# A change to a kernel

A Trainium2 kernel in raw Bass. Each change is traced through the code before it is run; then its result is given, and at the end why.

## The inputs

From the reference program:

~~~python
D_MODEL = 1024
BATCH = 1
SEQ = 512
DEPTH = 4
DEC_BATCH = 8
DEC_SEQ = 1
PAST_LEN = 512
PAGE_SIZE = 128
N_MIXERS = 3
N_RET_LAYERS = (DEPTH + 2) // 3
N_POOL_LAYERS = (DEPTH + 1) // 3
N_DSA_LAYERS = DEPTH // 3
RET_HEADS = 4
RET_KEY_DIM = D_MODEL // RET_HEADS
RET_VAL_DIM = 2 * RET_KEY_DIM
RET_CHUNK = 128
RET_IN = 2 * RET_HEADS * RET_KEY_DIM + 2 * RET_HEADS * RET_VAL_DIM
POOL_WINDOWS = (2, 4, 8, 16)
POOL_GROUP_DIM = D_MODEL // len(POOL_WINDOWS)
POOL_HIST = max(POOL_WINDOWS) - 1
ATTN_HEADS = 8
ATTN_HEAD_DIM = D_MODEL // ATTN_HEADS
IDX_HEADS = 4
IDX_DIM = 64
IDX_SCALE = (IDX_HEADS ** -0.5) * (IDX_DIM ** -0.5)
TOPK_MAX = 256
DSA_Q_BLOCK = 16
DSA_IN = 3 * D_MODEL + IDX_HEADS * IDX_DIM + IDX_DIM + IDX_HEADS
FFN_DIM = -(-8 * D_MODEL // (3 * 256)) * 256
ROPE_THETA = 10000.0
LN_EPS = 1e-5
DEEPNORM_ALPHA = (2.0 * DEPTH) ** 0.25
DEEPNORM_BETA = (8.0 * DEPTH) ** -0.25
kernel_name = "hybrid_retention_pool_dsa_decoder_step"
def setup_inputs(seed: int = 0) -> dict:
    key = jax.random.key(seed)
    ks = jax.random.split(key, 24)
    n_pages = PAST_LEN // PAGE_SIZE
    n_used = DEC_BATCH * n_pages
    n_phys = n_used + (n_used + 3) // 4
    def nrm(k, shape, scale):
        return jax.random.normal(k, shape, F32) * scale
    hv = RET_HEADS * RET_VAL_DIM
    return {
        "x_prompt": nrm(ks[0], (BATCH, SEQ, D_MODEL), 1.0),
        "x_sample": nrm(ks[1], (DEC_BATCH, DEC_SEQ, D_MODEL), 1.0),
        "state_ret": nrm(ks[2], (N_RET_LAYERS, DEC_BATCH, RET_HEADS, RET_KEY_DIM, RET_VAL_DIM), 0.5),
        "state_pool": nrm(ks[3], (N_POOL_LAYERS, DEC_BATCH, POOL_HIST, D_MODEL), 1.0),
        "cache_k": nrm(ks[4], (N_DSA_LAYERS, n_phys, PAGE_SIZE, ATTN_HEADS, ATTN_HEAD_DIM), 1.0),
        "cache_v": nrm(ks[5], (N_DSA_LAYERS, n_phys, PAGE_SIZE, ATTN_HEADS, ATTN_HEAD_DIM), 1.0),
        "cache_kidx": nrm(ks[6], (N_DSA_LAYERS, n_phys, PAGE_SIZE, IDX_DIM), 1.0),
        "page_table": jax.random.permutation(ks[7], n_phys)[:n_used].reshape(DEC_BATCH, n_pages).astype(jnp.int32),
        "ret_w_in": nrm(ks[8], (N_RET_LAYERS, D_MODEL, RET_IN), D_MODEL ** -0.5),
        "ret_norm_g": 1.0 + nrm(ks[9], (N_RET_LAYERS, hv), 0.02),
        "ret_w_out": nrm(ks[10], (N_RET_LAYERS, hv, D_MODEL), hv ** -0.5 * DEEPNORM_BETA),
        "pool_w_grp": nrm(ks[11], (N_POOL_LAYERS, len(POOL_WINDOWS), POOL_GROUP_DIM, POOL_GROUP_DIM),
                          POOL_GROUP_DIM ** -0.5 * DEEPNORM_BETA),
        "pool_scale": 1.0 + nrm(ks[12], (N_POOL_LAYERS, D_MODEL), 0.02),
        "dsa_w_in": nrm(ks[13], (N_DSA_LAYERS, D_MODEL, DSA_IN), D_MODEL ** -0.5),
        "dsa_w_out": nrm(ks[14], (N_DSA_LAYERS, D_MODEL, D_MODEL), D_MODEL ** -0.5 * DEEPNORM_BETA),
        "ffn_w_in": nrm(ks[15], (DEPTH, D_MODEL, 2 * FFN_DIM), D_MODEL ** -0.5),
        "ffn_w_out": nrm(ks[16], (DEPTH, FFN_DIM, D_MODEL), FFN_DIM ** -0.5 * DEEPNORM_BETA),
        "ln_g": 1.0 + nrm(ks[17], (DEPTH, 2, D_MODEL), 0.02),
        "ln_b": nrm(ks[18], (DEPTH, 2, D_MODEL), 0.02),
    }
def setup_inputs(seed=0):
    import zlib
    import numpy as np
    out = dict(_drawn_inputs(seed))
    spreads = {}
    factors = {'ret_norm_g': 8.0, 'pool_scale': 8.0}
    for name, (base, spread) in spreads.items():
        noise = np.random.default_rng([zlib.crc32(name.encode()), seed]).standard_normal(out[name].shape)
        drawn = base * np.exp(spread * noise) if base else spread * noise
        out[name] = __import__('jax').numpy.asarray(drawn.astype(out[name].dtype))
    for name, factor in factors.items():
        out[name] = (out[name] * factor).astype(out[name].dtype)
    return out
~~~

## The kernel

This version passes the check below. Parts that the changes do not touch are left out, as marked.

~~~python
from contextlib import ExitStack
import numpy as np
import concourse.bass as bass
from concourse import mybir
P = 128
D = 1024
DC = D // P
SEQ = 512
NB = 8
T = SEQ + NB
HALF = T // 2
QT = SEQ // P
# ... lines 13 to 15 left out
RH, RK, RV = 4, 256, 512
# ... lines 17 to 19 left out
AH, AD = 8, 128
IH, ID = 4, 64
# ... lines 22 to 30 left out
ASCALE = float(AD) ** -0.5
# ... lines 32 to 38 left out
U32 = mybir.dt.uint32
# ... lines 40 to 60 left out
PER = {
# ... lines 62 to 75 left out
    "kv": dict(d_raw=4, rot=2, d_rope=6, qa_h=2, qa_l=2, k_hi=2, k_lo=2, ks_cp=4, kk_tp=2, vv_tp=2, kn_cp=4, vn_cp=4,
               vv_hi=2, vv_lo=2, kv_out=128, s_mm=8, s_sc=8, nmx=8, p_exp=8, p_rc=8, p_n=8, p_tp=8, p_hi=8, p_lo=8,
               pv=2, o_hi=2, o_lo=2),
# ... lines 79 to 103 left out
class Marks:
# ... lines 105 to 110 left out
        for stage, passes, units in STAGES:
# ... lines 112 to 120 left out
    def here(self, stage, i=0):
        per, first = self.per(stage), self.first[stage]
        def at(name, k):
            name = SHARED.get(name, name)
            return self.sem[name], i * per.get(name, 0) + (first[name] + k)
        return at
# ... lines 127 to 130 left out
    def slot(self, stage, i, k):
# ... lines 132 to 162 left out
SC_AT = [0, 0, 2 * P, 5 * P]
BIAS_AT = [0, P, 3 * P, 6 * P]
# ... lines 165 to 178 left out
def trunk(nc, A, O):
    with ExitStack() as ctx:
        marks = Marks(nc, ctx)
        S = marks.sem
        V, C, G, M = nc.vector, nc.scalar, nc.gpsimd, nc.tensor
# ... lines 184 to 186 left out
        x_h = sb("x_h", [P, DC, T], F32R)
        x_l = sb("x_l", [P, DC, T], F32R)
# ... lines 189 to 202 left out
        ps = ctx.enter_context(nc.psum_tensor("ps", [P, 8, 512], F32))
        def view(buf, start, a, b):
            return buf[:, start:start + a * b].rearrange("p (a b) -> p a b", a=a)
# ... lines 206 to 235 left out
        d_raw, d_f, d_t = view(wf, 0, 2, T), view(wf, 1040, 2, T), wf[:, 2080:2600]
        rl = view(wf, 2600, 2, SEQ)
        kn, vn = view(wf, 2600, QT, P), view(wf, 3112, QT, P)
        pe_ = view(wf, 3624, 2, SEQ)
        dtab, itab = view(wf, 6240, 2, T), view(wf, 7280, 2, T)
        bias, sc = wf[:, 8320:9600], wf[:, 9600:10752]
        rotm, roti, causal = wf[:, 10752:10880], wf[:, 10880:11008], wf[:, 11008:11136]
        kvs = wf[:, 11136:11392].rearrange("p (w d) -> p w d", w=2)
        qs_d, ks_d, vs_d = (wf[:, 11392 + 64 * n:11456 + 64 * n].rearrange("p (h b) -> p h b", h=AH) for n in range(3))
        qi_h, qi_l = view(rr, 8320, 2, T), view(rr, 9360, 2, T)
        ki_h, ki_l = rr[:, 10400:10920], rr[:, 10920:11440]
        q_h, q_l = view(rr, 0, AH, T), view(rr, AH * T, AH, T)
        qa_h, qa_l, ka_h, ka_l = (rr[:, 8320 + n * T:8840 + n * T] for n in range(4))
        va_h, va_l = view(rr, 10400, QT, P), view(rr, 10912, QT, P)
        p_h, p_l = view(rr, 11424, 2, SEQ), view(rr, 12448, 2, SEQ)
        o_h, o_l = q_h, q_l
# ... lines 252 to 255 left out
        dmx, dnm, dsm, drc = (tiny[:, 32 + 4 * n:36 + 4 * n] for n in range(4))
# ... lines 257 to 265 left out
        idx_u, row, part = (wf[0:NB, 4660 + P * n:4660 + P * (n + 1)] for n in range(3))
        far, far_new, rows = wf[0:NB, 5044:5172], wf[0:NB, 5172:5173], wf[:, 5174:5182]
# ... lines 268 to 276 left out
        def halves(ap):
            return ap.rearrange("p (h t) -> p h t", h=2)
# ... lines 279 to 334 left out
        def split_hi(act, stage, i, k):
            n, m = slot_of(stage, i, k), columns(stage, i, k)
            if kind_of(stage) == "ret":
                turn = (marks.unit(stage, i, k) // 4 + 1) * 16
            else:
                turn = (i * (marks.where[stage][1] // 4) + ((marks.unit0[stage] + k) // 4 + 1)) * 16
            act.wait_ge(S[f"w_in{n}"], turn)
            C.activation(whole(stage, k, w_h[:, n % 2, 0:m]), landed(stage, k, n, m), ACT.Copy).then_inc(S["w_hi"], 1)
        def split_lo(dve, stage, i, k):
# ... lines 344 to 348 left out
        def split_next(which, eng, stage, i, k):
            then = marks.next_unit(stage, i, k, 2)
            if then:
                if which is split_hi:
                    eng.wait_ge(*unit_mark("mm", stage, i, k))
                which(eng, *then)
        def multiply(pe, stage, i, k, rhs_h, rhs_l, cs, part=None):
            n = slot_of(stage, i, k)
            part = part or range(cs)
            if part[0] == 0:
                pe.wait_ge(*unit_mark("w_lo", stage, i, k))
            wh = w_h[:, n % 2, :].rearrange("p (c n) -> p c n", n=P)
            wl = w_l[:, n % 2, :].rearrange("p (c n) -> p c n", n=P)
            for c in part:
                for lhs, rhs, term in ((wh, rhs_h, 0), (wh, rhs_l, 1), (wl, rhs_h, 2)):
                    for b, cols in enumerate(prompt_halves()):
                        mm = M.matmul(ps[:, 2 * (n % 2) + b, 0:HALF], lhs[:, c, :], rhs[:, c, cols],
                                      start=(c == 0 and term == 0), stop=(c == cs - 1 and term == 2))
            if part[-1] == cs - 1:
                mm.then_inc(S["mm"], 1)
        def multiply_half(pe, stage, i, k, rhs_h, rhs_l, cs, b):
# ... lines 370 to 373 left out
            cols = prompt_halves()[b]
# ... lines 375 to 405 left out
        def three(out, lhs_h, lhs_l, rhs_h, rhs_l, start=True, stop=True):
            M.matmul(out, lhs_h, rhs_h, start=start, stop=False)
            M.matmul(out, lhs_h, rhs_l, start=False, stop=False)
            return M.matmul(out, lhs_l, rhs_h, start=False, stop=stop)
        def apart(eng):
            eng.wait_ge(S["tiny_c"], 2)
        def carry(eng):
            eng.sem_inc(S["carried"], 1)
# ... lines 414 to 456 left out
        def _(pool):
# ... lines 458 to 460 left out
            def ret(stage):
# ... lines 462 to 464 left out
                def head(ap, i, b=None):
# ... lines 466 to 548 left out
            def kv_out(stage, n):
                past = marks.here("past" + stage[2:])
                for i in range(n):
                    at = marks.here(stage, i)
                    for q in range(2):
# ... lines 554 to 557 left out
                        for w, (name, src, few) in enumerate((("kn_cp", kn, 6), ("vn_cp", vn, 7))):
                            pool.wait_ge(*at(name, 2 * q + 2))
                            cols = bass.ds(i * (2 * AD) + q * AD, AD)
# ... lines 561 to 613 left out
        def _(act):
# ... lines 615 to 625 left out
            def ret(stage):
# ... lines 627 to 630 left out
                def before_gates(i):
# ... lines 632 to 637 left out
                    def raw_qk(n):
                        if i:
                            act.wait_ge(*marks.here(stage, i - 1)("ot", n + 1))
                        C.activation(halves(raw[:, n]), acc[slot_of(stage, i, n) % 2], ACT.Copy,
                                     scale=1.0 if n < 2 else RK ** -0.5).then_inc(S["raw_qk"], 1)
# ... lines 643 to 650 left out
                    def kn_hi(t):
                        act.wait_ge(*at("kt", t // 2 + 1))
                        C.activation(kn_h[:, t], ps[:, 4 + t // 2, (t % 2) * RK:(t % 2 + 1) * RK], ACT.Copy,
                                     scale=hc(i, t, t + 1)).then_inc(S["kn_hi"], 1)
# ... lines 655 to 669 left out
                    def gate_hi(i, t):
                        act.wait_ge(*marks.here(stage, i)("gate_m", t + 1))
                        cols = slice(t * P, (t + 1) * P) if t < QT else slice(SEQ, T)
# ... lines 673 to 779 left out
            def d_copy(at, k, stage, i, unit, slot):
                act.wait_ge(*unit_mark("mm", stage, i, unit))
                C.activation(halves(d_raw[:, slot]), acc[unit % 2], ACT.Copy).then_inc(S["d_raw"], 1)
# ... lines 783 to 803 left out
            def queries(stage):
                at = marks.here(stage)
                def point(n):
# ... lines 807 to 812 left out
                    elif n == 3:
                        act.wait_ge(*at("ki_w", 1))
                        C.activation(wcol, ps[0:32, 6, 301:302], ACT.Copy, scale=float(D)).then_inc(S["wcol"], 1)
                        C.activation(rel[:, PAST:PAST + 1], ps[0:32, 6, 300:301], ACT.Relu, scale=float(D)
# ... lines 817 to 823 left out
                        C.activation(rel[:, 0:PAST], ps[0:32, 6, :], ACT.Relu).then_inc(S["rel"], 1)
                    elif n == 15:
                        act.wait_ge(*at("sc_mm", 1))
                        C.activation(scs[:, 0:PAST], ps[0:NB, 7, :], ACT.Copy).then_inc(S["sc_cp"], 1)
                        C.activation(scs[:, PAST:PAST + 1], ps[0:NB, 6, 0:1], ACT.Copy).then_inc(S["sc_cp"], 1)
                for k in range(8):
                    act.wait_ge(*at("d_rope", 3 * (k - 2) + 3))
                    d_copy(at, k, stage, 0, k, k % 2)
                    split_next(split_hi, act, stage, 0, k)
                    point(2 * k)
                    act.wait_ge(*at("d_rope", 3 * k + 3))
# ... lines 835 to 875 stand in the diff
                C.activation(sm[:, 0:TOPK], ps[0:64, 4, 0:TOPK], ACT.Copy).then_inc(S["b64"], 1)
                C.activation(sm[:, TOPK:TOPK + 1], ps[0:64, 7, 303:304], ACT.Copy).then_inc(S["b64"], 1)
                act.wait_ge(*at("smx", 2))
                C.activation(sm, sm, ACT.Exp, bias=smc[:, 1:2], scale=ASCALE, accum_out=smc[:, 2:3]).then_inc(S["sm_e"], 1)
                act.wait_ge(*at("osum", 2))
                C.activation(o_h[:, :, SEQ:T], osum.rearrange("p b h -> p h b"), ACT.Copy).then_inc(S["o_hi"], 1)
            def p_hi(at, m, t):
                w = (t + 1) * P
                act.wait_ge(*at("p_tp", m + 1))
                C.activation(p_h[:, t % 2, 0:w], ps[:, 4 + t, 0:w], ACT.Copy).then_inc(S["p_hi"], 1)
            def up(stage, n):
                for i in passes(act, n):
                    at = marks.here(stage, i)
                    for q in range(2):
                        act.wait_ge(*unit_mark("mm", stage, i, 2 * q))
                        C.activation(halves(sil[:, q]), acc[0], ACT.Silu).then_inc(S["sil"], 1)
                        split_next(split_hi, act, stage, i, 2 * q)
                        split_next(split_hi, act, stage, i, 2 * q + 1)
# ... lines 894 to 904 left out
            def norm(stage, which):
# ... lines 906 to 908 left out
                for c in range(DC):
                    act.wait_ge(*at("ln_e", c + 1))
                    col = which * DC + c
                    def affine(to):
                        return C.activation(to[:, c, :], ln_e[:, c], ACT.Identity, scale=lncol[:, 0, col:col + 1],
                                            bias=lncol[:, 1, col:col + 1])
# ... lines 915 to 955 left out
        def _(dve):
# ... lines 957 to 986 left out
            def ret(stage):
# ... lines 988 to 990 left out
                def before_gates(i):
# ... lines 992 to 1014 left out
                    def v_lo(n):
                        dve.wait_ge(*at("v_hi", n + 1))
                        if n < VC:
                            cols = slice(n * P, (n + 1) * P)
# ... lines 1019 to 1057 left out
                    def gate(i, t):
# ... lines 1059 to 1061 left out
                        cols, n = (slice(t * P, (t + 1) * P), P) if t < QT else (slice(SEQ, T), NB)
                        V.tensor_tensor(sg[:, :, cols], view(ps[:, OT_BANK[t]], 0, VC, n), sg[:, :, cols], ALU.mult
                                        ).then_inc(S["gate_m"], 1)
                    def gate_lo(i, t):
                        dve.wait_ge(*marks.here(stage, i)("gate_hi", t + 1))
                        cols = slice(t * P, (t + 1) * P) if t < QT else slice(SEQ, T)
# ... lines 1068 to 1190 left out
            def pooling(stage):
# ... lines 1192 to 1210 left out
                for g, w in enumerate(WINDOWS):
# ... lines 1212 to 1214 left out
                    for l in range(g + 1):
                        to, sh, n = win[l % 2], 2 ** l, done[0]
# ... lines 1217 to 1224 left out
                    win_op(n, lambda: V.scalar_tensor_tensor(dd[:, :, 16:SEQ], last[:, :, 16:SEQ], 1.0 / w,
                                                             xs[:, :, 16:SEQ], ALU.mult, ALU.subtract))
                    win_op(0, lambda: V.tensor_tensor(dd[:, :, 0:16], last[:, :, 0:16], table, ALU.mult))
                    dve.wait_ge(*at("pl_hist", 2))
                    past = ps[:, 6 + g // 2, (g % 2) * 240:(g % 2) * 240 + 240].rearrange("p (c b t) -> p c b t", c=2, b=NB)
                    for c in range(2):
                        win_op(0, lambda: V.tensor_reduce(dd[:, c, SEQ:T], past[:, c, :, HIST - w + 1:HIST], AX.X, ALU.add))
                    n = done[0]
                    win_op(n, lambda: V.tensor_tensor(dd[:, :, 0:16], dd[:, :, 0:16], xs[:, :, 0:16], ALU.subtract))
                    win_op(0, lambda: V.tensor_tensor(dd[:, :, SEQ:T], dd[:, :, SEQ:T], xd, ALU.add))
                    n = done[0]
                    win_op(n, lambda: V.scalar_tensor_tensor(dd[:, :, SEQ:T], dd[:, :, SEQ:T], 1.0 / w, xd, ALU.mult,
                                                             ALU.subtract))
                    assert done[0] == POOL_OPS[g], done
                    dve.wait_ge(*at("d_hi", g + 1))
                    V.tensor_tensor(d_l[:, 2 * g:2 * g + 2], dd, d_h[:, 2 * g:2 * g + 2].bitcast(F32), ALU.subtract
                                    ).then_inc(S["d_lo"], 1)
# ... lines 1242 to 1251 stand in the diff
            def index(stage):
                at = marks.here(stage)
                dve.wait_ge(*at("tab_in", 80))
                for k in range(4):
                    split_next(split_lo, dve, stage, 0, k)
                    if k < 3:
                        d_rotate(at, k, itab, k % 2, k % 2)
                        dve.wait_ge(*at("d_rope", 3 * k + 3))
                        keep = qi_d[:, k] if k < 2 else ki_d
                        V.tensor_copy(keep, d_f[:, k % 2, SEQ:T]).then_inc(S["sv_i"], 1)
                        dve.wait_ge(*at("d_hi", k + 1))
                        hi, lo = (qi_h[:, k, :], qi_l[:, k, :]) if k < 2 else (ki_h, ki_l)
                        V.tensor_tensor(lo, d_f[:, k % 2], hi.bitcast(F32), ALU.subtract).then_inc(S["d_lo"], 1)
                dve.wait_ge(*at("ki_cp", 4))
                for n in range(12):
                    t, h = n // 4 + 1, n % 4
                    w, to, ev = (t + 1) * P, SC_AT[t], (t - 1) * 5 + h
# ... lines 1269 to 1272 left out
                    else:
                        dve.wait_ge(*at("sc", ev))
                        V.scalar_tensor_tensor(sc[:, to:to + w], rl[:, n % 2, 0:w], wi[:, t, h:h + 1], sc[:, to:to + w],
                                               ALU.mult, ALU.add).then_inc(S["sc"], 1)
# ... lines 1277 to 1280 left out
            def queries(stage):
# ... lines 1282 to 1314 left out
                for k in range(8):
# ... lines 1316 to 1321 left out
                    V.tensor_tensor(q_l[:, k], d_f[:, k % 2], q_h[:, k].bitcast(F32), ALU.subtract).then_inc(S["q_lo"], 1)
                    for r in range(6):
                        pick(6 * k + r)
                V.tensor_copy(bias[:, 0:P], causal).then_inc(S["bias"], 1)
                dve.wait_ge(*at("pick", 96))
                for t in range(1, QT):
                    w = (t + 1) * P
                    V.tensor_scalar(bias[:, BIAS_AT[t]:BIAS_AT[t] + w], sc[:, SC_AT[t]:SC_AT[t] + w], 0.5 * GONE, -BIG,
                                    ALU.is_gt, ALU.mult).then_inc(S["bias"], 1)
                dve.wait_ge(*at("bias", 4))
            def attend(stage, n):
                dve.wait_ge(*marks.here(stage)("kv_out", 0))
                late = marks.here("past" + stage[2:])
                dve.wait_ge(*late("sc_cp", 0))
                def select(op):
                    r = op // 3
                    if op % 3 == 0:
                        if r:
                            dve.wait_ge(*late("sp_pick", op))
                        V.max(mx8[0:NB], scs).then_inc(S["sp_pick"], 1)
                    elif op % 3 == 1:
                        dve.wait_ge(*late("sp_pick", op))
                        V.max_index(idx_u[:, 8 * r:8 * r + 8].bitcast(U32), mx8[0:NB], scs).then_inc(S["sp_pick"], 1)
                    else:
                        dve.wait_ge(*late("sp_pick", op))
                        V.match_replace(scs, mx8[0:NB], scs, GONE).then_inc(S["sp_pick"], 1)
                def find_rows():
                    dve.wait_ge(*late("sp_pick", 3 * ROUNDS))
                    V.tensor_copy(part, idx_u.bitcast(U32)).then_inc(S["row"], 1)
                    V.tensor_scalar(far_new, scs[:, PAST:PAST + 1], 0.5 * GONE, -BIG, ALU.is_gt, ALU.mult
                                    ).then_inc(S["row"], 1)
                    dve.wait_ge(*late("row", 1))
                    V.tensor_scalar(far, part, float(PAST), -BIG, ALU.is_ge, ALU.mult).then_inc(S["row"], 1)
                    V.tensor_scalar(row, part, float(PAST - 1), base[:, 0:1], ALU.min, ALU.add).then_inc(S["row"], 1)
                    for j in range(1, PAGES):
                        dve.wait_ge(*late("row", 2 * j + 2))
                        V.tensor_scalar(idx_u, part, float(j * P), base[:, j:j + 1], ALU.is_ge, ALU.mult
# ... lines 1359 to 1412 stand in the diff
                                ks_d.rearrange("p h b -> p b h"), ALU.mult).then_inc(S["pr"], 1)
                V.memset(pz, 0.0).then_inc(S["pz"], 1)
                for b in range(NB):
                    dve.wait_ge(*at(f"kp_in{b}", 16))
                    dve.wait_ge(*at("qc", b + 1))
                    keys = picked[b].rearrange("p (a n) -> p a n", a=2)
                    V.tensor_tensor(keys, keys, ps[:, 2 * (b % 2):2 * (b % 2) + 2, :], ALU.mult).then_inc(S["kmm"], 1)
                    dve.wait_ge(*at("kmm", b + 1))
                    V.tensor_reduce(sp_[:, b * AH:(b + 1) * AH], picked[b].rearrange("p (h d) -> p h d", h=AH), AX.X, ALU.add
                                    ).then_inc(S["kr_v"], 1)
                dve.wait_ge(*at("s64", 1))
                dve.wait_ge(*at("b64", 2))
                V.tensor_tensor(sm[:, 0:TOPK], ps[0:64, 6, 0:TOPK], sm[:, 0:TOPK], ALU.add).then_inc(S["sm"], 1)
                V.scalar_tensor_tensor(sm[:, TOPK:TOPK + 1], ps[0:64, 7, 0:1], float(D), sm[:, TOPK:TOPK + 1],
                                       ALU.mult, ALU.add).then_inc(S["sm"], 1)
# ... lines 1428 to 1430 left out
                V.tensor_scalar(smc[:, 1:2], smc[:, 0:1], -ASCALE, None, ALU.mult).then_inc(S["smx"], 1)
                dve.wait_ge(*at("sm_e", 1))
                V.reciprocal(smc[:, 3:4], smc[:, 2:3]).then_inc(S["sm_n"], 1)
                dve.wait_ge(*at("sm_n", 1))
                V.tensor_scalar(sm, sm, smc[:, 3:4], None, ALU.mult).then_inc(S["sm_n"], 1)
                dve.wait_ge(*at("sm_n", 2))
                V.tensor_scalar(dg, ident[0:64, 0:64], sm[:, TOPK:TOPK + 1], None, ALU.mult).then_inc(S["dg"], 1)
# ... lines 1438 to 1441 left out
                V.scalar_tensor_tensor(osum, view(ps[:, 7], 64, NB, AH), float(D), vs_d.rearrange("p h b -> p b h"),
                                       ALU.mult, ALU.mult).then_inc(S["osum"], 1)
# ... lines 1444 to 1456 left out
            def p_lo(at, m, t):
                w = (t + 1) * P
                dve.wait_ge(*at("p_hi", m + 1))
                V.tensor_tensor(p_l[:, t % 2, 0:w], ps[:, 4 + t, 0:w], p_h[:, t % 2, 0:w].bitcast(F32), ALU.subtract
                                ).then_inc(S["p_lo"], 1)
# ... lines 1462 to 1546 left out
        def _(pe):
            def turn(out, src, n):
                return M.transpose(out, src, ident[0:n, 0:n])
# ... lines 1550 to 1559 left out
            def ret(stage):
# ... lines 1561 to 1587 left out
                for i in range(RH):
# ... lines 1589 to 1625 left out
                    def turn_outputs(i, t, free):
# ... lines 1627 to 1630 left out
                        for c in range(VC):
                            if t < QT:
                                mm = turn(ps[:, OT_BANK[t], c * P:(c + 1) * P], normed(t)[:, c * P:(c + 1) * P], P)
                            else:
                                rows = ident[0:36, 0:64].rearrange("p (j g) -> p g j", j=2)[:, 0:NB // 2]
                                mm = M.matmul(ps[:, OT_BANK[t], c * NB:(c + 1) * NB], normed(t)[0:36, c * P:(c + 1) * P],
                                              rows, start=True, stop=True)
# ... lines 1638 to 1736 left out
            def pooling(stage):
# ... lines 1738 to 1745 left out
                for c in range(DC):
                    mm = turn(ps[:, 6 + c // 4, (c % 4) * n:(c % 4 + 1) * n], hist[0:n, c * P:(c + 1) * P], n)
                    if c % 4 == 3:
                        mm.then_inc(S["pl_hist"], 1)
                for g in range(4):
                    pe.wait_ge(*unit_mark("w_lo", stage, 0, g))
                    pe.wait_ge(*at("d_lo", g + 1))
                    pe.wait_ge(*(at("y_sc", 2 * g) if g else at("z_add", 0)))
                    slot = slot_of(stage, 0, g) % 2
                    wh, wl = (w[:, slot, 0:512].rearrange("p (c n) -> p c n", c=2) for w in (w_h, w_l))
                    for m in range(2):
                        for b, cols in enumerate(prompt_halves()):
                            for c in range(2):
                                to = slice(m * P, (m + 1) * P)
# ... lines 1760 to 1768 stand in the diff
                pe.wait_ge(*at("z_add", 0))
                multiply_first(pe, stage, x_h, x_l)
                pe.wait_ge(*at("tab_in", 80))
                for k in range(4):
                    if k >= 2:
                        pe.wait_ge(*at("d_raw", k - 1))
                        multiply(pe, stage, 0, k, x_h, x_l, DC)
                    if k < 3:
                        pe.wait_ge(*at("d_raw", k + 1))
                        if k:
                            pe.wait_ge(*at("d_rope", 3 * k))
                        rotate(at, k, roti, k % 2)
                pe.wait_ge(*at("d_rope", 9))
                pe.wait_ge(*at("d_raw", 4))
                for t in range(QT):
                    turn(ps[:, 6, t * P:(t + 1) * P], d_raw[:, 1, t * P:(t + 1) * P], P)
                    turn(ps[:, 7, P + t * ID:P + (t + 1) * ID], d_f[0:ID, 0, t * P:(t + 1) * P], ID)
                turn(ps[0:NB, 7, 0:P], d_raw[:, 1, SEQ:T], P)
                turn(ps[0:NB, 7, 384:448], d_f[0:ID, 0, SEQ:T], ID).then_inc(S["wi_tp"], 1)
                pe.wait_ge(*at("d_lo", 3))
                for n in range(12):
                    t, h = n // 4 + 1, n % 4
                    rows, tile = slice(ID * (h % 2), ID * (h % 2) + ID), slice(t * P, (t + 1) * P)
                    w = (t + 1) * P
                    pe.wait_ge(*(at("rl", n - 3) if n >= 4 else at("ki_cp", 4)))
                    three(ps[:, 4 + n % 4, 0:w], qi_h[rows, h // 2, tile], qi_l[rows, h // 2, tile], ki_h[rows, 0:w],
                          ki_l[rows, 0:w]).then_inc(S["s_idx"], 1)
            def queries(stage):
                at = marks.here(stage)
                def point(n):
# ... lines 1799 to 1829 left out
                    elif n == 15:
                        pe.wait_ge(*at("rel", 2))
                        pe.wait_ge(*at("lw", 1))
                        M.matmul(ps[0:NB, 7, :], lw, rel[:, 0:PAST], start=True, stop=True)
                        M.matmul(ps[0:NB, 6, 0:1], lw, rel[:, PAST:PAST + 1], start=True, stop=True
                                 ).then_inc(S["sc_mm"], 1)
                pe.wait_ge(*at("rl", 0))
                for k in range(8):
                    pe.wait_ge(*at("d_raw", k - 1))
                    multiply(pe, stage, 0, k, x_h, x_l, DC)
                    point(2 * k)
                    pe.wait_ge(*at("d_raw", k + 1))
                    pe.wait_ge(*at("d_rope", 3 * k))
                    rotate(at, k, rotm, k % 2)
                    point(2 * k + 1)
            def attend(stage, n):
                pieces = [(0, range(0, 4)), (0, range(4, 8)), (1, range(0, 2)), (1, range(2, 4))]
                pe.wait_ge(*marks.here(stage)("d_raw", 0))
# ... lines 1848 to 1898 stand in the diff
                    mm = three(ps[:, 4, t * P:(t + 1) * P], va_h[:, j], va_l[:, j], p_h[:, t % 2, j * P:(j + 1) * P],
                               p_l[:, t % 2, j * P:(j + 1) * P], j == 0, j == t)
                return mm
            def past(stage):
                at = marks.here(stage)
                def spread_q(b):
                    if b >= 2:
                        pe.wait_ge(*at("kmm", b - 1))
                    for h in range(AH):
                        mm = M.matmul(ps[:, 2 * (b % 2) + h // 4, (h % 4) * AD:(h % 4 + 1) * AD],
                                      qs_d[:, h, b:b + 1].to_broadcast([P, P]), ident[:], start=True, stop=True)
# ... lines 1910 to 1912 left out
                pe.wait_ge(*at("o_lo", 0))
                M.matmul(ps[0:64, 4, 0:TOPK], expand, far, start=True, stop=True)
                pe.wait_ge(*at("pr", 1))
                M.matmul(ps[0:64, 7, 0:1], prod, avg[:, 0:1], start=True, stop=True)
                M.matmul(ps[0:64, 7, 303:304], expand, far_new, start=True, stop=True).then_inc(S["b64_mm"], 1)
# ... lines 1918 to 1920 left out
                turn(ps[0:64, 6, 0:TOPK], sp_, P).then_inc(S["s64"], 1)
                pe.wait_ge(*at("dg", 1))
                turn(ps[:, 6, 0:64], sm[:, 0:TOPK], 64)
                M.matmul(ps[:, 7, 64:128], avg[0:64, :], dg, start=True, stop=True).then_inc(S["pt_t"], 1)
# ... lines 1925 to 2077 left out
~~~

## The check

Each version is built for the chip and then run in the instruction-level simulator with its race detector on. The run must end, and the outputs must be finite and agree with the reference within bounds. A version can fail by a data race, a semaphore race, a deadlock, NaN or inf, wrong values, a read of memory that it has not written, or a refusal by the build. The simulator fills memory that was never written with NaN and refuses most reads of bytes that still belong to an earlier tile.

## Change 1, to the kernel above

~~~diff
--- before.py
+++ after.py
@@ -835,41 +835,48 @@
                     C.activation(q_h[:, k, :], d_f[:, k % 2], ACT.Copy).then_inc(S["q_hi"], 1)
                     point(2 * k + 1)
             def attend(stage, n):
-                for i in range(n):
+                def key_row(g):
+                    at, q = marks.here(stage, g // 2), g % 2
+                    act.wait_ge(*at("d_rope", 3 * q))
+                    d_copy(at, 0, stage, g // 2, 2 * q, 0)
+                    split_next(split_hi, act, stage, g // 2, 2 * q)
+                def query(g):
+                    at, q = marks.here(stage, g // 2), g % 2
+                    act.wait_ge(*at("s_mm", 4 * q))
+                    C.activation(qa_h.rearrange("p (o t) -> p o t", o=1), q_h[:, g:g + 1, :], ACT.Copy).then_inc(S["qa_h"], 1)
+                key_row(0)
+                query(0)
+                for g in range(2 * n):
+                    i, q = g // 2, g % 2
                     at = marks.here(stage, i)
-                    for q in range(2):
-                        head = bass.ds(i * 2 + q, 1) if not isinstance(i, int) else slice(2 * i + q, 2 * i + q + 1)
-                        act.wait_ge(*at("d_rope", 3 * q))
-                        d_copy(at, 0, stage, i, 2 * q, 0)
-                        split_next(split_hi, act, stage, i, 2 * q)
-                        apart(act)
-                        act.wait_ge(*at("pv", q))
-                        C.activation(qa_h.rearrange("p (o t) -> p o t", o=1), q_h[:, head, :], ACT.Copy
-                                     ).then_inc(S["qa_h"], 1)
-                        act.wait_ge(*at("vv_tp", q))
-                        d_copy(at, 1, stage, i, 2 * q + 1, 1)
-                        split_next(split_hi, act, stage, i, 2 * q + 1)
-                        act.wait_ge(*at("d_rope", 3 * q + 3))
-                        C.activation(ka_h, d_f[:, 0], ACT.Copy).then_inc(S["k_hi"], 1)
-                        act.wait_ge(*at("kv_out", 64 * q))
-                        act.wait_ge(*at("kk_tp", q + 1))
-                        C.activation(kn, view(ps[:, 6], 0, QT, P), ACT.Copy).then_inc(S["kn_cp"], 1)
-                        C.activation(kvs[0:NB, 0], ps[0:NB, 4, 0:P], ACT.Copy).then_inc(S["kn_cp"], 1)
-                        act.wait_ge(*at("vv_tp", q + 1))
-                        C.activation(va_h, view(ps[:, 7], 0, QT, P), ACT.Copy).then_inc(S["vv_hi"], 1)
-                        C.activation(vn, view(ps[:, 7], 0, QT, P), ACT.Copy).then_inc(S["vn_cp"], 1)
-                        C.activation(kvs[0:NB, 1], ps[0:NB, 5, 0:P], ACT.Copy).then_inc(S["vn_cp"], 1)
-                        for t in range(QT):
-                            w, m = (t + 1) * P, 4 * q + t
-                            act.wait_ge(*at("nmx", m + 1))
-                            C.activation(pe_[:, t % 2, 0:w], pe_[:, t % 2, 0:w], ACT.Exp, bias=dnm[:, t:t + 1],
-                                         accum_out=dsm[:, t:t + 1]).then_inc(S["p_exp"], 1)
-                            if t:
-                                p_hi(at, m - 1, t - 1)
-                        p_hi(at, 4 * q + 3, 3)
-                        apart(act)
-                        act.wait_ge(*at("pv", q + 1))
-                        C.activation(o_h[:, head, 0:SEQ], ps[:, 4:5, :], ACT.Copy).then_inc(S["o_hi"], 1)
+                    act.wait_ge(*at("d_rope", 3 * q + 3))
+                    act.wait_ge(*at("s_mm", 4 * q))
+                    C.activation(ka_h, d_f[:, 0], ACT.Copy).then_inc(S["k_hi"], 1)
+                    act.wait_ge(*at("vv_tp", q))
+                    d_copy(at, 1, stage, i, 2 * q + 1, 1)
+                    split_next(split_hi, act, stage, i, 2 * q + 1)
+                    act.wait_ge(*at("kv_out", 64 * q))
+                    act.wait_ge(*at("kk_tp", q + 1))
+                    C.activation(kvs[0:NB, 0], ps[0:NB, 5, P:2 * P], ACT.Copy).then_inc(S["kn_cp"], 1)
+                    C.activation(kn, view(ps[:, 6], 0, QT, P), ACT.Copy).then_inc(S["kn_cp"], 1)
+                    act.wait_ge(*at("vv_tp", q + 1))
+                    C.activation(kvs[0:NB, 1], ps[0:NB, 5, 0:P], ACT.Copy).then_inc(S["vn_cp"], 1)
+                    C.activation(va_h, view(ps[:, 7], 0, QT, P), ACT.Copy).then_inc(S["vv_hi"], 1)
+                    C.activation(vn, view(ps[:, 7], 0, QT, P), ACT.Copy).then_inc(S["vn_cp"], 1)
+                    for t in range(QT):
+                        w, m = (t + 1) * P, 4 * q + t
+                        act.wait_ge(*at("nmx", m + 1))
+                        C.activation(pe_[:, t % 2, 0:w], pe_[:, t % 2, 0:w], ACT.Exp, bias=dnm[:, t:t + 1],
+                                     accum_out=dsm[:, t:t + 1]).then_inc(S["p_exp"], 1)
+                        if t:
+                            p_hi(at, m - 1, t - 1)
+                        if g < 2 * n - 1 and t == 2:
+                            key_row(g + 1)
+                    p_hi(at, 4 * q + 3, 3)
+                    if g < 2 * n - 1:
+                        query(g + 1)
+                    act.wait_ge(*at("pv", q + 1))
+                    C.activation(o_h[:, g:g + 1, 0:SEQ], ps[:, 4:5, :], ACT.Copy).then_inc(S["o_hi"], 1)
             def past(stage):
                 at = marks.here(stage)
                 act.wait_ge(*at("b64_mm", 1))
@@ -1242,10 +1249,10 @@
                     if g:
                         residual(g - 1)
                 residual(3)
-            def d_rotate(at, k, tab, slot, to):
+            def d_rotate(at, k, tab, slot, to, bank=4):
                 dve.wait_ge(*at("rot", k + 1))
                 dve.wait_ge(*at("d_rope", 3 * k))
-                V.tensor_tensor(halves(d_t), ps[:, 4:6, 0:HALF], halves(tab[:, 1]), ALU.mult).then_inc(S["d_rope"], 1)
+                V.tensor_tensor(halves(d_t), ps[:, bank:bank + 2, 0:HALF], halves(tab[:, 1]), ALU.mult).then_inc(S["d_rope"], 1)
                 V.tensor_tensor(d_f[:, to], d_raw[:, slot], tab[:, 0], ALU.mult).then_inc(S["d_rope"], 1)
                 dve.wait_ge(*at("d_rope", 3 * k + 2))
                 V.tensor_tensor(d_f[:, to], d_f[:, to], d_t, ALU.add).then_inc(S["d_rope"], 1)
@@ -1359,54 +1366,67 @@
                                         ).then_inc(S["row"], 1)
                         dve.wait_ge(*late("row", 2 * j + 3))
                         V.tensor_tensor(row, row, idx_u, ALU.add).then_inc(S["row"], 1)
-                for i in range(n):
+                def key_row(g):
+                    at, q = marks.here(stage, g // 2), g % 2
+                    dve.wait_ge(*at("k_hi", q))
+                    dve.wait_ge(*at("kk_tp", q))
+                    d_rotate(at, q, dtab, 0, 0, 5)
+                def query(g):
+                    at, q = marks.here(stage, g // 2), g % 2
+                    dve.wait_ge(*at("qa_h", q + 1))
+                    dve.wait_ge(*at("s_mm", 4 * q))
+                    V.tensor_copy(qa_l.rearrange("p (o t) -> p o t", o=1), q_l[:, g:g + 1, :].bitcast(F32)
+                                  ).then_inc(S["qa_l"], 1)
+                split_next(split_lo, dve, stage, 0, 0)
+                query(0)
+                key_row(0)
+                for g in range(2 * n):
+                    i, q = g // 2, g % 2
                     at = marks.here(stage, i)
-                    for q in range(2):
-                        head = slice(2 * i + q, 2 * i + q + 1)
-                        split_next(split_lo, dve, stage, i, 2 * q)
-                        dve.wait_ge(*at("qa_h", q + 1))
-                        V.tensor_copy(qa_l.rearrange("p (o t) -> p o t", o=1), q_l[:, head, :].bitcast(F32)
-                                      ).then_inc(S["qa_l"], 1)
-                        d_rotate(at, q, dtab, 0, 0)
-                        dve.wait_ge(*at("d_rope", 3 * q + 3))
-                        V.tensor_copy(ks_d[:, head], d_f[:, 0:1, SEQ:T]).then_inc(S["ks_cp"], 1)
-                        dve.wait_ge(*at("k_hi", q + 1))
-                        V.tensor_tensor(ka_l, d_f[:, 0], ka_h.bitcast(F32), ALU.subtract).then_inc(S["k_lo"], 1)
-                        split_next(split_lo, dve, stage, i, 2 * q + 1)
-                        dve.wait_ge(*at("d_raw", 2 * q + 2))
-                        V.tensor_copy(vs_d[:, head], d_raw[:, 1:2, SEQ:T]).then_inc(S["ks_cp"], 1)
-                        dve.wait_ge(*at("vn_cp", 2 * q + 2))
-                        V.tensor_tensor(va_l, view(ps[:, 7], 0, QT, P), va_h.bitcast(F32), ALU.subtract
-                                        ).then_inc(S["vv_lo"], 1)
-                        if 2 * i + q == 6:
-                            find_rows()
-                            dve.wait_ge(*late("row_t", 1))
-                            V.tensor_copy(rows.bitcast(U32), ps[:, 7, 0:NB]).then_inc(S["row_c"], 1)
-                        for t in range(QT):
-                            w, m, to = (t + 1) * P, 4 * q + t, BIAS_AT[t]
-                            dve.wait_ge(*at("s_mm", m + 1))
-                            if t >= 2:
-                                dve.wait_ge(*at("p_tp", m - 1))
-                            carry(dve)
-                            V.tensor_tensor_reduce(out=pe_[:, t % 2, 0:w], in0=ps[:, 4 + t, 0:w], in1=bias[:, to:to + w],
-                                                   scale=ASCALE, scalar=-3.0e38, op0=ALU.add, op1=ALU.max,
-                                                   accum_out=dmx[:, t:t + 1]).then_inc(S["s_sc"], 1)
-                            dve.wait_ge(*at("s_sc", m + 1))
-                            V.tensor_scalar(dnm[:, t:t + 1], dmx[:, t:t + 1], -1.0, None, ALU.mult).then_inc(S["nmx"], 1)
-                            if 2 * i + q < 6:
-                                select(2 * (4 * (2 * i + q) + t))
-                                select(2 * (4 * (2 * i + q) + t) + 1)
-                            dve.wait_ge(*at("p_exp", m + 1))
-                            V.reciprocal(drc[:, t:t + 1], dsm[:, t:t + 1]).then_inc(S["p_rc"], 1)
-                            dve.wait_ge(*at("p_rc", m + 1))
-                            V.tensor_scalar(pe_[:, t % 2, 0:w], pe_[:, t % 2, 0:w], drc[:, t:t + 1], None, ALU.mult
-                                            ).then_inc(S["p_n"], 1)
-                            if t:
-                                p_lo(at, m - 1, t - 1)
-                        p_lo(at, 4 * q + 3, 3)
-                        dve.wait_ge(*at("o_hi", q + 1))
-                        V.tensor_tensor(o_l[:, head, 0:SEQ], ps[:, 4:5, :], o_h[:, head, 0:SEQ].bitcast(F32), ALU.subtract
-                                        ).then_inc(S["o_lo"], 1)
+                    dve.wait_ge(*at("d_rope", 3 * q + 3))
+                    V.tensor_copy(ks_d[:, g:g + 1], d_f[:, 0:1, SEQ:T]).then_inc(S["ks_cp"], 1)
+                    dve.wait_ge(*at("k_hi", q + 1))
+                    V.tensor_tensor(ka_l, d_f[:, 0], ka_h.bitcast(F32), ALU.subtract).then_inc(S["k_lo"], 1)
+                    split_next(split_lo, dve, stage, i, 2 * q + 1)
+                    dve.wait_ge(*at("d_raw", 2 * q + 2))
+                    V.tensor_copy(vs_d[:, g:g + 1], d_raw[:, 1:2, SEQ:T]).then_inc(S["ks_cp"], 1)
+                    dve.wait_ge(*at("vn_cp", 2 * q + 2))
+                    V.tensor_tensor(va_l, view(ps[:, 7], 0, QT, P), va_h.bitcast(F32), ALU.subtract
+                                    ).then_inc(S["vv_lo"], 1)
+                    if g == 6:
+                        find_rows()
+                        dve.wait_ge(*late("row_t", 1))
+                        V.tensor_copy(rows.bitcast(U32), ps[:, 7, 0:NB]).then_inc(S["row_c"], 1)
+                    for t in range(QT):
+                        w, m, to = (t + 1) * P, 4 * q + t, BIAS_AT[t]
+                        dve.wait_ge(*at("s_mm", m + 1))
+                        if t >= 2:
+                            dve.wait_ge(*at("p_tp", m - 1))
+                        carry(dve)
+                        V.tensor_tensor_reduce(out=pe_[:, t % 2, 0:w], in0=ps[:, 4 + t, 0:w], in1=bias[:, to:to + w],
+                                               scale=ASCALE, scalar=-3.0e38, op0=ALU.add, op1=ALU.max,
+                                               accum_out=dmx[:, t:t + 1]).then_inc(S["s_sc"], 1)
+                        dve.wait_ge(*at("s_sc", m + 1))
+                        V.tensor_scalar(dnm[:, t:t + 1], dmx[:, t:t + 1], -1.0, None, ALU.mult).then_inc(S["nmx"], 1)
+                        if g < 6:
+                            select(2 * (4 * g + t))
+                            select(2 * (4 * g + t) + 1)
+                        dve.wait_ge(*at("p_exp", m + 1))
+                        V.reciprocal(drc[:, t:t + 1], dsm[:, t:t + 1]).then_inc(S["p_rc"], 1)
+                        dve.wait_ge(*at("p_rc", m + 1))
+                        V.tensor_scalar(pe_[:, t % 2, 0:w], pe_[:, t % 2, 0:w], drc[:, t:t + 1], None, ALU.mult
+                                        ).then_inc(S["p_n"], 1)
+                        if t:
+                            p_lo(at, m - 1, t - 1)
+                    if g < 2 * n - 1:
+                        split_next(split_lo, dve, stage, (g + 1) // 2, 2 * ((g + 1) % 2))
+                    p_lo(at, 4 * q + 3, 3)
+                    if g < 2 * n - 1:
+                        key_row(g + 1)
+                        query(g + 1)
+                    dve.wait_ge(*at("o_hi", q + 1))
+                    V.tensor_tensor(o_l[:, g:g + 1, 0:SEQ], ps[:, 4:5, :], o_h[:, g:g + 1, 0:SEQ].bitcast(F32), ALU.subtract
+                                    ).then_inc(S["o_lo"], 1)
             def past(stage):
                 at = marks.here(stage)
                 V.tensor_tensor(prod.rearrange("p (b h) -> p b h", b=NB), qs_d.rearrange("p h b -> p b h"),
@@ -1760,9 +1780,9 @@
                                 mm = three(ps[:, 2 * m + b, 0:HALF], wh[:, c, to], wl[:, c, to],
                                            d_h[:, 2 * g + c, cols], d_l[:, 2 * g + c, cols], c == 0, c == 1)
                     mm.then_inc(S["mm"], 1)
-            def rotate(at, k, m, slot):
+            def rotate(at, k, m, slot, bank=4):
                 for b, cols in enumerate(prompt_halves()):
-                    mm = M.matmul(ps[:, 4 + b, 0:HALF], m, d_raw[:, slot, cols], start=True, stop=True)
+                    mm = M.matmul(ps[:, bank + b, 0:HALF], m, d_raw[:, slot, cols], start=True, stop=True)
                 mm.then_inc(S["rot"], 1)
             def index(stage):
                 at = marks.here(stage)
@@ -1848,51 +1868,58 @@
                 for k, part in pieces:
                     multiply(pe, stage, 0, k, x_h, x_l, DC, part)
                 late = marks.here("past" + stage[2:])
-                for i in range(n):
+                def key_row(g):
+                    at, q = marks.here(stage, g // 2), g % 2
+                    pe.wait_ge(*at("d_raw", 2 * q + 1))
+                    rotate(at, q, rotm, 0, 5)
+                pe.wait_ge(*late("sc_cp", 0))
+                key_row(0)
+                for g in range(2 * n):
+                    i, q = g // 2, g % 2
                     at = marks.here(stage, i)
-                    for q in range(2):
-                        pe.wait_ge(*at("d_raw", 2 * q + 1))
-                        pe.wait_ge(*at("o_lo", q))
-                        rotate(at, q, rotm, 0)
-                        multiply(pe, stage, i, 2 * q + 1, x_h, x_l, DC, range(4, 8))
-                        pe.wait_ge(*at("d_rope", 3 * q + 3))
-                        pe.wait_ge(*at("p_lo", 4 * q))
-                        for t in range(QT):
-                            turn(ps[:, 6, t * P:(t + 1) * P], d_f[:, 0, t * P:(t + 1) * P], P)
-                        turn(ps[0:NB, 4, 0:P], d_f[:, 0, SEQ:T], P).then_inc(S["kk_tp"], 1)
-                        pe.wait_ge(*at("d_raw", 2 * q + 2))
-                        for t in range(QT):
-                            turn(ps[:, 7, t * P:(t + 1) * P], d_raw[:, 1, t * P:(t + 1) * P], P)
-                        turn(ps[0:NB, 5, 0:P], d_raw[:, 1, SEQ:T], P).then_inc(S["vv_tp"], 1)
-                        pe.wait_ge(*at("qa_l", q + 1))
-                        pe.wait_ge(*at("k_lo", q + 1))
-                        for t in range(QT):
-                            w, tile = (t + 1) * P, slice(t * P, (t + 1) * P)
-                            if t == 0:
-                                pe.wait_ge(*at("kn_cp", 2 * q + 2))
-                            elif t == 1:
-                                pe.wait_ge(*at("vn_cp", 2 * q + 2))
-                            elif t == 3:
-                                pe.wait_ge(*at("vv_lo", q + 1))
-                                if 2 * i + q == 6:
-                                    pe.wait_ge(*late("row", 10))
-                                    turn(ps[:, 7, 0:NB], row, NB).then_inc(S["row_t"], 1)
-                                    pe.wait_ge(*late("row_c", 1))
-                            three(ps[:, 4 + t, 0:w], qa_h[:, tile], qa_l[:, tile], ka_h[:, 0:w], ka_l[:, 0:w]
-                                  ).then_inc(S["s_mm"], 1)
-                        for t in range(QT):
-                            m = 4 * q + t
-                            if q == 0:
-                                multiply(pe, stage, i, 2 + pieces[t][0], x_h, x_l, DC, pieces[t][1])
-                            elif i < n - 1:
-                                multiply(pe, stage, i + 1, pieces[t][0], x_h, x_l, DC, pieces[t][1])
-                            pe.wait_ge(*at("p_n", m + 1))
-                            for j in range(t + 1):
-                                mm = turn(ps[:, 4 + t, j * P:(j + 1) * P], pe_[:, t % 2, j * P:(j + 1) * P], P)
-                            mm.then_inc(S["p_tp"], 1)
-                            if t:
-                                output(at, m - 1, t - 1)
-                        output(at, 4 * q + 3, 3).then_inc(S["pv"], 1)
+                    multiply(pe, stage, i, 2 * q + 1, x_h, x_l, DC, range(4, 8))
+                    pe.wait_ge(*at("d_rope", 3 * q + 3))
+                    for t in range(QT):
+                        turn(ps[:, 6, t * P:(t + 1) * P], d_f[:, 0, t * P:(t + 1) * P], P)
+                    turn(ps[0:NB, 5, P:2 * P], d_f[:, 0, SEQ:T], P).then_inc(S["kk_tp"], 1)
+                    pe.wait_ge(*at("d_raw", 2 * q + 2))
+                    pe.wait_ge(*at("p_lo", 4 * q))
+                    for t in range(QT):
+                        turn(ps[:, 7, t * P:(t + 1) * P], d_raw[:, 1, t * P:(t + 1) * P], P)
+                    turn(ps[0:NB, 5, 0:P], d_raw[:, 1, SEQ:T], P).then_inc(S["vv_tp"], 1)
+                    pe.wait_ge(*at("qa_l", q + 1))
+                    pe.wait_ge(*at("k_lo", q + 1))
+                    for t in range(QT):
+                        w, tile = (t + 1) * P, slice(t * P, (t + 1) * P)
+                        if t == 0:
+                            pe.wait_ge(*at("o_lo", q))
+                        elif t == 1:
+                            pe.wait_ge(*at("kn_cp", 2 * q + 1))
+                            pe.wait_ge(*at("vn_cp", 2 * q + 1))
+                        elif t == 2:
+                            pe.wait_ge(*at("kn_cp", 2 * q + 2))
+                        elif t == 3:
+                            pe.wait_ge(*at("vv_lo", q + 1))
+                            if g == 6:
+                                pe.wait_ge(*late("row", 10))
+                                turn(ps[:, 7, 0:NB], row, NB).then_inc(S["row_t"], 1)
+                                pe.wait_ge(*late("row_c", 1))
+                        three(ps[:, 4 + t, 0:w], qa_h[:, tile], qa_l[:, tile], ka_h[:, 0:w], ka_l[:, 0:w]
+                              ).then_inc(S["s_mm"], 1)
+                    for t in range(QT):
+                        m = 4 * q + t
+                        if g < 2 * n - 1:
+                            multiply(pe, stage, (g + 1) // 2, 2 * ((g + 1) % 2) + pieces[t][0], x_h, x_l, DC, pieces[t][1])
+                        pe.wait_ge(*at("p_n", m + 1))
+                        for j in range(t + 1):
+                            mm = turn(ps[:, 4 + t, j * P:(j + 1) * P], pe_[:, t % 2, j * P:(j + 1) * P], P)
+                        mm.then_inc(S["p_tp"], 1)
+                        if t == 3 and g < 2 * n - 1:
+                            pe.wait_ge(*at("p_lo", m))
+                            key_row(g + 1)
+                        if t:
+                            output(at, m - 1, t - 1)
+                    output(at, 4 * q + 3, 3).then_inc(S["pv"], 1)
             def output(at, m, t):
                 pe.wait_ge(*at("p_lo", m + 1))
                 for j in range(t + 1):
~~~

### Trace

1. The diff, hunk by hunk.
- ACT `attend`: `key_row(g)` and `query(g)` are hoisted, both `apart(act)` waits go, and `ka_h` gains `s_mm` at 4q. `kvs[0:NB, 0]` now reads `ps[0:NB, 5, P:2 * P]` instead of bank 4, before `kn`. `kvs[0:NB, 1]` is copied before `va_h` and `vn`.
- DVE `d_rotate`: a `bank` argument, default 4.
- DVE `attend`: `key_row` rotates from banks 5 and 6, `query` is hoisted behind `p_lo(…, 3)`, and `split_lo` moves.
- PE `rotate`: a `bank` argument, default 4.
- PE `attend`: the rotation for g+1 goes to banks 5 and 6 inside t == 3. The K sample turn goes to bank 5, columns 128:256. The `o_lo`, `kn_cp`, `vn_cp` and `p_lo` waits move.

2. Does the hoisted `d_copy` overwrite `d_raw[:, 0]` too early? For g=0, `key_row(1)` on ACT waits `d_rope` at 3, which is after all three rotation operations of g=0. The first of these waits for `rot`, so PE has read slot 0 as well. For g=1, `key_row(2)` has i=1, q=0 and waits `d_rope` at 6, again the full previous count. Slot 0 is free.

3. Do accumulator banks 0 to 3 and the weight units keep their order? At g=0, t=0 and t=1 PE does unit 2 into banks 0 and 1. Unit 0 was copied out before `d_raw` 1, which `key_row(0)` waited for. At t=2 and t=3 it does the first half of unit 3 into banks 2 and 3, after the wait for `d_raw` 2. The second half follows at the top of g=1. The final trip g=7 multiplies nothing new in its t loop, as `g < 2 * n - 1` says. Unit 2(g+1) has its low part from the `split_next(split_lo, ...)` of unit 2g, issued at the end of trip g-1 or before the loop. The order of `w_hi` and `w_lo` stays 2, 3, 4, and so on.

4. Can the hoisted rotation deadlock? At g=0, t=3 PE waits `p_n` 4, then `p_lo` 3, then `d_raw` 3. ACT issues `d_raw` 3 in its t == 2 trip, after `p_hi` for t=1, and needs only `mm` of unit 2, which PE finished in its t=1 trip. DVE gives `p_lo` 3 in its t=3 trip. DVE then does `split_lo`, whose high half came from that same ACT `key_row`, then `p_lo` 4, and waits for `rot` 2. PE has issued that rotation before the last output. `query(1)` on ACT waits `s_mm` 4, already met, and precedes the `pv` wait. DVE's `query(1)` needs only that and `s_mm`. No cycle appears.

5. Is anything live in banks 5 and 6 when `rotate(at, q, rotm, 0, 5)` writes them? Bank 5 was last read by `p_lo` for t=1 and bank 6 by `p_lo` for t=2. `pe.wait_ge(*at("p_lo", m))` with m=3 covers both, and each `p_lo` follows its `p_hi`. In the first trip ACT gives `d_raw` 1 only after the `d_rope` mark of the queries, and PE waits `late("sc_cp", 0)` for bank 6. The K turns over bank 6 wait `d_rope` 3q+3, which is after DVE's read of the rotation.

6. Buffers: `ka_h` is rewritten after `s_mm` 4q, so the last scores have read it. `d_f[:, 0]` is rewritten after `k_hi` q and `kk_tp` q, and its other readers are on DVE itself, which by then has waited for its own later `s_sc` marks. `qa_h` and `qa_l` are rewritten after `s_mm` 4q. Head g+1 is not yet replaced by an output, since `o_h` of trip g writes only head g. `va_h` is rewritten after ACT's own `pv` wait of the previous trip.

7. The new place of the K sample row. PE issues `turn(ps[0:NB, 5, P:2 * P], d_f[:, 0, SEQ:T], P).then_inc(S["kk_tp"], 1)`. It then waits `d_raw` 2q+2 and `p_lo` 4q, writes four turns to bank 7, and issues `turn(ps[0:NB, 5, 0:P], d_raw[:, 1, SEQ:T], P)`. ACT waits `kk_tp` q+1 and reads `C.activation(kvs[0:NB, 0], ps[0:NB, 5, P:2 * P], ACT.Copy)`. Both touch bank 5 on partitions 0 to 7, which is one quadrant. The columns differ, 0:128 against 128:256, so no bytes overlap. PSUM does not forgive that: the Trainium skill's page "PSUM — Partial Sum Buffer" states that a TensorE write and a ScalarE read in one bank and quadrant at the same time collide, disjoint columns included.

8. Does some wait order the two? For g=0 the PE write needs `d_raw` 2 and `p_lo` 0. ACT increments `d_raw` 2 in `d_copy(at, 1, ...)`, ahead of the `kvs` read in its stream, so that says nothing about the read. `p_lo` 0 is already met. In the other direction the ACT read needs `kv_out` 0 and `kk_tp` 1. `kk_tp` 1 comes from the turn before the V turns, and `vv_tp` 1 is awaited only after the `kvs[0:NB, 0]` and `kn` copies. So the V sample turn and the K sample read are unordered either way. At g=1 the PE waits are `d_raw` 4 and `p_lo` 4, with the same gap. At g=7 it is `d_raw` 2q+2 and `p_lo` 4q once more.

9. Does the later wait `kn_cp` 2q+1 help? It stands at t == 1 of the score loop, before `three(ps[:, 4 + t, ...])` writes bank 5. That guards the score, but the V turn was issued well before it. In the old text the K row was in bank 4 and the V row in bank 5, so `kk_tp` alone was enough for the first read. The move to a shared bank removed that separation.

10. Remaining places, briefly. Bank 4 is first written in trip g by score t=0, after `o_lo` q, so the old output has been read. Bank 6 is rewritten at t == 2 after `kn_cp` 2q+2, which is now the `kn` copy. Bank 7 is turned into after `p_lo` 4q and rescored after `vv_lo`. `va_l` waits `vn_cp` 2q+2, so the ACT and DVE reads of bank 7 stay apart. The `tiny_c` mark behind `apart` is incremented in lines left out, but the buffers around the removed waits are ordered by steps 2 and 6.

11. Weighing. No deadlock, stale operand or wrong count was found. The one fault is the unordered pair on bank 5 in every trip: PE's V sample turn and ACT's K sample copy. A detector that judges PSUM by bank should report it at the first head of the attention stage, while one that judged only by bytes would let the version through. The forecast is a data race in the form of a PSUM bank conflict.

Verdict before the run: it fails with a data race (chance of passing: 12 in 100).

### Result

The version failed with a data race.

~~~text
PsumBankConflict: PSUM bank conflict (core 0): Activation READ(ps) and the earlier PE WRITE(ps) both use PSUM bank 5, partitions 0-31, and nothing orders them: the earlier instruction is PE instruction #11168 and engine Activation is only synchronized with PE instructions through #11163.
Prior Instruction I-20101 :  PE Matmult out=[dt.float32@ps_set+2560:[[4096, 8], [1, 128]]] in=[dt.float32@ident_set:[[128, 128], [1, 128]], dt.float32@wf_set+1032:[[11924, 128], [1, 8]]] start_tensor_calc=True stop_tensor_calc=True is_transpose=True tile_size=(128, 32) tile_position=(0, 0)  update:S[vv_tp]++1
Current Instruction I-3709 : ACT Activation wait:S[kk_tp]>=1 out=[dt.float32@wf_set+11136:[[11924, 8], [1, 128]]] in=[dt.float32@ps_set+2688:[[4096, 8], [1, 128]], 0, 1, 0] func=ActivationFunctionType.Copy  update:S[kn_cp]++1
~~~

## Trying a fix

Steps 7 to 9 found it: PE #11168, the V sample turn that raises `vv_tp`, writes bank 5 while ACT I-3709 reads it on `kk_tp` alone, synchronized only through #11163. ACT must wait `vv_tp` at q+1 before the `kvs[0:NB, 0]` copy; both bank 5 rows then precede both copies.

~~~diff
--- before.py
+++ after.py
@@ -858,7 +858,7 @@
                     act.wait_ge(*at("kv_out", 64 * q))
                     act.wait_ge(*at("kk_tp", q + 1))
+                    act.wait_ge(*at("vv_tp", q + 1))
                     C.activation(kvs[0:NB, 0], ps[0:NB, 5, P:2 * P], ACT.Copy).then_inc(S["kn_cp"], 1)
                     C.activation(kn, view(ps[:, 6], 0, QT, P), ACT.Copy).then_inc(S["kn_cp"], 1)
-                    act.wait_ge(*at("vv_tp", q + 1))
                     C.activation(kvs[0:NB, 1], ps[0:NB, 5, 0:P], ACT.Copy).then_inc(S["vn_cp"], 1)
                     C.activation(va_h, view(ps[:, 7], 0, QT, P), ACT.Copy).then_inc(S["vv_hi"], 1)
~~~

After `vv_tp` q+1 the next PE write to bank 5 is score t == 1, which waits `kn_cp` 2q+1 and `vn_cp` 2q+1, so both copies are fenced on both sides. No count changes. The V turns need only `d_raw` 2q+2, issued earlier on ACT, and the earlier `p_lo` 4q, so no cycle arises. The remaining risk is a second conflict hidden by this one, perhaps around the removed `apart` waits or the first rotation into banks 5 and 6. Chance of passing: 82 in 100.

The patched version passed the check.

The pass confirms that `vv_tp` q+1 orders the pair on bank 5 and that no second fault lay behind it in the simulator; the patched version was not run on a chip. The patch cures the fault. It gives up the overlap of the K sample and `kn` copies with PE's V turns. A PE wait for `kn_cp` 2q+1 just before the V sample turn was another place, which would leave the `kn` copy free; it was not run.

## Why change 1 failed

The rule is in the message and on the page "PSUM — Partial Sum Buffer": two engines may not touch one bank and quadrant at once, disjoint columns included. The old kernel kept the K row in bank 4 and the V row in bank 5, so `kk_tp` alone was enough for the first read.

By that page a chip that overlaps the two accesses raises `PSUM_COLLISION`, and colliding reads mostly return wrong data. How often they would overlap here was not run.

The trace in hindsight. The forecast before the run was right. Steps 7, 8 and 9 decided it and hold. The result settles step 11's doubt whether the detector judges by bank or by bytes: it judges by bank and by partitions 0-31. The lines of `tiny_c` are left out; steps 2 and 6 order the buffers without them. The patched version, which keeps the hoisted rotation in banks 5 and 6 and both sample rows in bank 5, passed, which supports steps 4 and 5 under the simulator.

To carry over. When a change moves a PSUM result into free columns of another bank, take the new write and each new read in turn. List every access, read or write, that another engine makes to the same bank and quadrant, and look for what orders the two; disjoint columns do not separate them.
